# A change to a kernel

A Trainium2 kernel in raw Bass. Each change is traced through the code before it is run; then its result is given, and at the end why.

## The inputs

From the reference program:

~~~python
D_MODEL = 1024
BATCH = 1
SEQ = 512
DEPTH = 2
CHUNK = 64
LEFT_CHUNKS = 8
BAND = LEFT_CHUNKS + 1
N_HEADS = 16
HEAD_DIM = D_MODEL // N_HEADS
D_ATT = N_HEADS * HEAD_DIM
REL_CLIP = 128
N_REL = 2 * REL_CLIP + 1
D_RNN = ((4 * D_MODEL // 3 + 127) // 128) * 128
RNN_BLOCKS = 16
RNN_BLOCK_DIM = D_RNN // RNN_BLOCKS
CONV_WIDTH = 4
LRU_C = 8.0
D_FF = ((8 * D_MODEL // 3 + 127) // 128) * 128
EPS = 1e-6
IN_SPLITS = (D_RNN, 2 * D_RNN, 2 * D_RNN + D_ATT, 2 * D_RNN + 2 * D_ATT,
             2 * D_RNN + 3 * D_ATT, 2 * D_RNN + 3 * D_ATT + D_MODEL)
D_IN = 2 * D_RNN + 3 * D_ATT + 2 * D_MODEL
kernel_name = "hybrid_rglru_chunkattn_macaron"
_drawn_inputs = setup_inputs
def setup_inputs(seed: int = 0) -> dict:
    key = jax.random.key(seed)
    ks = jax.random.split(key, 32)
    nrm = lambda k, shape, scale: jax.random.normal(k, shape, jnp.float32) * scale
    gain = lambda k, shape: 1.0 + 0.02 * jax.random.normal(k, shape, jnp.float32)
    u = jax.random.uniform(ks[9], (DEPTH, D_RNN), jnp.float32, minval=0.9, maxval=0.999)
    a0 = u ** (1.0 / LRU_C)
    return {
        "x": nrm(ks[0], (BATCH, SEQ, D_MODEL), 1.0),
        "norm_ffn1": gain(ks[1], (DEPTH, D_MODEL)),
        "ffn1_w_gate": nrm(ks[2], (DEPTH, D_MODEL, D_FF), D_MODEL ** -0.5),
        "ffn1_w_up": nrm(ks[3], (DEPTH, D_MODEL, D_FF), D_MODEL ** -0.5),
        "ffn1_w_down": nrm(ks[4], (DEPTH, D_FF, D_MODEL), D_FF ** -0.5),
        "norm_mix": gain(ks[5], (DEPTH, D_MODEL)),
        "w_in": nrm(ks[6], (DEPTH, D_MODEL, D_IN), D_MODEL ** -0.5),
        "gate_bias": nrm(ks[7], (DEPTH, 2 * D_MODEL), 0.01),
        "conv_w": nrm(ks[8], (DEPTH, CONV_WIDTH, D_RNN), CONV_WIDTH ** -0.5),
        "conv_b": nrm(ks[10], (DEPTH, D_RNN), 0.01),
        "rg_w_a": nrm(ks[11], (DEPTH, RNN_BLOCKS, RNN_BLOCK_DIM, RNN_BLOCK_DIM), RNN_BLOCK_DIM ** -0.5),
        "rg_b_a": nrm(ks[12], (DEPTH, D_RNN), 0.01),
        "rg_w_x": nrm(ks[13], (DEPTH, RNN_BLOCKS, RNN_BLOCK_DIM, RNN_BLOCK_DIM), RNN_BLOCK_DIM ** -0.5),
        "rg_b_x": nrm(ks[14], (DEPTH, D_RNN), 0.01),
        "rg_lambda": jnp.log(a0) - jnp.log1p(-a0),
        "w_up_a": nrm(ks[15], (DEPTH, D_RNN, D_MODEL), D_RNN ** -0.5),
        "q_gain": gain(ks[16], (DEPTH, HEAD_DIM)),
        "k_gain": gain(ks[17], (DEPTH, HEAD_DIM)),
        "rel_table": nrm(ks[18], (DEPTH, N_HEADS, N_REL), 0.1),
        "w_up_b": nrm(ks[19], (DEPTH, D_ATT, D_MODEL), D_ATT ** -0.5),
        "w_out": nrm(ks[20], (DEPTH, D_MODEL, D_MODEL), D_MODEL ** -0.5),
        "norm_ffn2": gain(ks[21], (DEPTH, D_MODEL)),
        "ffn2_w_gate": nrm(ks[22], (DEPTH, D_MODEL, D_FF), D_MODEL ** -0.5),
        "ffn2_w_up": nrm(ks[23], (DEPTH, D_MODEL, D_FF), D_MODEL ** -0.5),
        "ffn2_w_down": nrm(ks[24], (DEPTH, D_FF, D_MODEL), D_FF ** -0.5),
    }
def setup_inputs(seed=0):
    import zlib
    import numpy as np
    out = dict(_drawn_inputs(seed))
    spreads = {}
    factors = {'norm_ffn1': 4.392,
     'norm_mix': 5.79,
     'gate_bias': 8.0,
     'rg_b_a': 23.293,
     'rg_b_x': 8.0,
     'q_gain': 8.0,
     'k_gain': 8.0,
     'rel_table': 7.362,
     'norm_ffn2': 4.984,
     'conv_b': 3.129}
    for name, (base, spread) in spreads.items():
        noise = np.random.default_rng([zlib.crc32(name.encode()), seed]).standard_normal(out[name].shape)
        drawn = base * np.exp(spread * noise) if base else spread * noise
        out[name] = __import__('jax').numpy.asarray(drawn.astype(out[name].dtype))
    for name, factor in factors.items():
        out[name] = (out[name] * factor).astype(out[name].dtype)
    return out
~~~

## The kernel

This version passes the check below. Parts that the changes do not touch are left out, as marked.

~~~python
from contextlib import ExitStack
import numpy as np
import concourse.bass as bass
from concourse import mybir
F32, F32R = mybir.dt.float32, mybir.dt.float32r
ACT, ALU = mybir.ActivationFunctionType, mybir.AluOpType
P = 128
D, S, DEPTH = 1024, 512, 2
HEADS, HD, CHUNK = 16, 64, 64
REL_CLIP, CONV, LRU_C, EPS = 128, 4, 8.0, 1e-6
RNN = ((4 * D // 3 + P - 1) // P) * P
RB = RNN // 16
FF = ((8 * D // 3 + P - 1) // P) * P
KD, KR, KF, KS = D // P, RNN // P, FF // P, S // P
PAIR = 2 * P
TURNS = FF // PAIR
SLOTS, AHEAD = 4, 3
CW = 4 * PAIR
XR0, YR0, Q0 = 0, RNN, 2 * RNN
K0, V0, G0 = Q0 + D, Q0 + 2 * D, Q0 + 3 * D
BANDS = [(m, g, k) for m in range(KR) for g in range(2) for k in (m - 1, m, m + 1) if 0 <= k < KR]
BPC = CW // P
RG_CHUNKS = -(-len(BANDS) // BPC)
G8 = [(0, 4), (4, 8)]
# ... lines 25 to 27 left out
UP_A = [G11A, G11A, G11B, G11B]
XR_CHUNKS = (KR // 2) * len(G8) + 1
FFN_CHUNKS = TURNS * 4 + (KD // 2) * len(G22)
MIX_CHUNKS = 2 * XR_CHUNKS + RG_CHUNKS + sum(map(len, UP_A)) + 2 * KD + 2 * KD + KD + KD + KD
CHUNKS = 2 * FFN_CHUNKS + MIX_CHUNKS
BEFORE_ATTENTION = FFN_CHUNKS + MIX_CHUNKS - 2 * KD
PAR, NPAR = {}, 0
for _name, _n in (("ffn1", KD), ("mix", KD), ("ffn2", KD), ("gate", 2 * KD), ("conv_w", CONV * KR), ("conv_b", KR),
                  ("b_a", KR), ("b_x", KR), ("lam", KR), ("q_gain", 1), ("k_gain", 1)):
    PAR[_name] = NPAR
    NPAR += _n
RELW = 2 * REL_CLIP + 1
RELPAD = 3 * P - 1
RELROW = 5 * P
TURNED = [(4, 0, KS * P, (0,)), (5, KS * P, KS * P, (1, 3)), (7, 2 * KS * P, 2 * P, (2,))]
HALF_LN2 = 0.5 * float(np.log(2.0))
TINY = 1e-37
PER_TURN = {"hi_made": 4, "lo_made": 4, "chunk_begun": 4, "for_act": 2, "for_dve": 2, "split_hi": 2, "split_lo": 2,
            **{f"bank_read{b}": 1 for b in range(4)}, **{f"raw_loaded{s}": 16 for s in range(SLOTS)}}
PER_LAYER = {
    "hi_made": CHUNKS, "lo_made": CHUNKS, "chunk_begun": CHUNKS, "for_act": 184, "for_dve": 148,
    "square_made": 3 * KD + 2 * KD, "square_used": 3 * KD + 2 * KD, "rstd_made": 3,
    "to_split": 3 * KD + KR + KD, "split_hi": 106, "split_lo": 98,
    "conv_begun": KR, "gated": KR, "tanh_made": KR, "logs_made": KR, "diff_made": KR, "drive_made": KR,
    "conv_step": 2 * KR, "scan_step": 2 * KR, "soft_step": 18, "lam_exp": 1, "decay_made": 1,
    "ga_used": KD, "qk_made": 2 * KD, "qk_rstd": 2 * KD, "band_masked": 1, "q_placed": HEADS + 2,
    "exp_made": HEADS * KS, "prob_made": HEADS * KS, "inv_made": HEADS,
    "bank_read0": 49, "bank_read1": 46, "bank_read2": 56, "bank_read3": 56, "bank_read4": 38, "bank_read5": 38,
    "bank_read6": 30, "bank_read7": 38,
    **{f"raw_loaded{s}": 16 * CHUNKS // SLOTS for s in range(SLOTS)},
    "band_loaded0": 16 * HEADS, "band_loaded1": 16 * HEADS, "par_loaded": 16}
class Count:
    def __init__(self, start):
        self.n, self.loops = start, {}
# ... lines 62 to 71 left out
    def step(self, sem, by=1):
        self.all[self.names[id(sem)]].n += by
    def made(self, sem, by=1):
        self.step(sem, by)
        return by
    def now(self, sem, back=0):
        self.step(sem, -back)
        v = self.all[self.names[id(sem)]].value()
        self.step(sem, back)
        return v
    def next(self, sem, by=1):
        self.step(sem, by)
        return self.now(sem)
    def enter(self, kind, table, reg, first=0):
        self.open[kind] = (table, first, {n: c.n for n, c in self.all.items()})
        for n, c in self.all.items():
            c.loops[kind] = (reg, table.get(n, 0))
            c.n -= first * table.get(n, 0)
    def leave(self, kind, passes):
        table, first, before = self.open.pop(kind)
        for n, c in self.all.items():
            per = table.get(n, 0)
            made = c.n + first * per - before[n]
            assert made in (0, per), (kind, n, made, per)
            c.n = before[n] + made * (passes - first)
            del c.loops[kind]
def trunk(nc, x_in, w_gate1, w_up1, w_down1, w_in, rg_band, w_up_a, w_up_b, w_out, w_gate2, w_up2, w_down2,
          params, rel_rev, out):
    rel_rows = nc.dram_tensor("rel_rows", (DEPTH * HEADS, RELROW), F32)
    rel_band = nc.dram_tensor("rel_band", (DEPTH * HEADS, P, S), F32)
    ctx = ExitStack()
    with ctx:
        def sb(name, shape, dt=F32):
            return ctx.enter_context(nc.sbuf_tensor(name, shape, dt))
        def sem(name):
            return ctx.enter_context(nc.semaphore(name))
        x = sb("x", [P, KD, S])
        h_hi, h_lo = sb("h_hi", [P, KD, S], F32R), sb("h_lo", [P, KD, S], F32R)
        raw = sb("raw", [P, SLOTS, CW])
        whi, wlo = sb("whi", [P, SLOTS, CW], F32R), sb("wlo", [P, SLOTS, CW], F32R)
        tmp = sb("tmp", [P, 2, S])
        square = sb("square", [P, 2, S])
        rstd = square[:, 0, :]
        ident, ones, ones_head = sb("ident", [P, P]), sb("ones", [P, P]), sb("ones_head", [P, P])
        par = sb("par", [P, NPAR])
        decay = sb("decay", [P, 2, KR])
        soft = sb("soft", [P, 4, KR])
# ... lines 119 to 121 left out
        def views(*parts):
            made = []
            with ExitStack() as scope:
                for n, (name, shape, dt) in enumerate(parts):
                    made.append(scope.enter_context(nc.sbuf_tensor(name, shape, dt)))
            return made
        R = KR * S
        act_hi, act_lo, gate, _ = views(("act_hi", [P, KF, S], F32R), ("act_lo", [P, KF, S], F32R),
                                        ("gate", [P, 2, S], F32), ("pad_f", [P, 2048], F32))
# ... lines 131 to 134 left out
        TRI = P * (KS * (KS + 1) // 2)
# ... lines 136 to 148 left out
        ps = ctx.enter_context(nc.psum_tensor("ps", [P, 8, S], F32))
        hi_made, lo_made, chunk_begun = sem("hi_made"), sem("lo_made"), sem("chunk_begun")
        raw_loaded = [sem(f"raw_loaded{s}") for s in range(SLOTS)]
        for_act, for_dve = sem("for_act"), sem("for_dve")
        bank_read = [sem(f"bank_read{b}") for b in range(8)]
        square_made, square_used, rstd_made = sem("square_made"), sem("square_used"), sem("rstd_made")
        to_split, split_hi, split_lo = sem("to_split"), sem("split_hi"), sem("split_lo")
        conv_begun, conv_step, gated, tanh_made = sem("conv_begun"), sem("conv_step"), sem("gated"), sem("tanh_made")
        logs_made, diff_made, drive_made = sem("logs_made"), sem("diff_made"), sem("drive_made")
# ... lines 158 to 161 left out
        band_loaded = [sem(f"band_loaded{n}") for n in range(2)]
        par_loaded = sem("par_loaded")
        counted = {
            "hi_made": hi_made, "lo_made": lo_made, "chunk_begun": chunk_begun, "for_act": for_act,
            "for_dve": for_dve, "square_made": square_made, "square_used": square_used, "rstd_made": rstd_made,
            "to_split": to_split, "split_hi": split_hi, "split_lo": split_lo, "conv_begun": conv_begun,
            "conv_step": conv_step, "gated": gated, "tanh_made": tanh_made, "logs_made": logs_made,
# ... lines 169 to 172 left out
            **{f"bank_read{b}": bank_read[b] for b in range(8)},
            **{f"raw_loaded{s}": raw_loaded[s] for s in range(SLOTS)},
            **{f"band_loaded{n}": band_loaded[n] for n in range(2)}}
        par_free = sem("par_free")
        x_loaded, rel_loaded, rel_padded, rel_stored, consts_made = (
            sem("x_loaded"), sem("rel_loaded"), sem("rel_padded"), sem("rel_stored"), sem("consts_made"))
        out_made, out_stored = sem("out_made"), sem("out_stored")
        STARTS = {"lo_made": SLOTS}
        def counts(**starts):
            return Counts(counted, {**STARTS, **starts})
        def mix_bank(n):
            return 2 + n % 6
        XR_T, RG_T, YR_T, UA_T, G_T, QK_T, V_T, UB_T, OUT_T = np.cumsum(
# ... lines 186 to 188 left out
        def _(sp):
            C = counts(lo_made=0)
# ... lines 191 to 198 left out
            def rows(w, kt):
                return w.rearrange("l (k p) n -> p (l k) n", p=P)
            def pairs(w, kt, l, col, n_pairs, groups):
                v_ = rows(w, kt)
                for j in range(n_pairs):
                    for a, b in (groups[j] if isinstance(groups[0], list) else groups):
                        load(v_[:, bass.ds(l * kt + a, b - a), col + j * PAIR:col + (j + 1) * PAIR], (b - a, PAIR))
            def ffn(w_gate, w_up, w_down, l):
                g_, u_ = rows(w_gate, KD), rows(w_up, KD)
                with sp.Fori(0, TURNS) as i:
                    C.enter("turn", PER_TURN, i)
                    for w in (g_, u_):
                        for a, b in G8:
                            load(w[:, bass.ds(l * KD + a, 4), bass.ds(i * PAIR, PAIR)], (4, PAIR))
                    C.leave("turn", TURNS)
                pairs(w_down, KF, l, 0, KD // 2, G22)
            sp.dma_start(x_tok[:, :, :], x_in.rearrange("b (t p) d -> p (b t) d", p=P)).then_inc(x_loaded, 16)
            sp.dma_start(rel_t[:, RELPAD:RELPAD + RELW], rel_rev).then_inc(rel_loaded, 16)
            with sp.Fori(0, DEPTH) as l:
                C.enter("layer", PER_LAYER, l)
                sp.wait_ge(par_free, l + 1)
                sp.dma_start(par[:, :].rearrange("p (a n) -> p a n", a=1),
                             params.rearrange("l p n -> p l n")[:, bass.ds(l, 1), :]).then_inc(par_loaded, 16)
                ffn(w_gate1, w_up1, w_down1, l)
                win = rows(w_in, KD)
# ... lines 224 to 262 left out
        def _(pool):
            C = counts()
# ... lines 265 to 307 left out
        def _(act):
            C = counts()
            place = [0]
            def ring(n=1):
                for _ in range(n):
                    s = place[0] % SLOTS
                    place[0] += 1
                    act.wait_ge(chunk_begun, C.next(chunk_begun))
                    act.wait_ge(raw_loaded[s], C.next(raw_loaded[s], 16))
                    nc.scalar.activation(whi[:, s, :], raw[:, s, :], ACT.Copy).then_inc(hi_made, C.made(hi_made))
            def col(name, j=0):
                return par[:, PAR[name] + j:PAR[name] + j + 1]
            def read(b, dst, func, **how):
                act.wait_ge(for_act, C.next(for_act))
                nc.scalar.activation(dst, ps[:, b, :], func, **how).then_inc(bank_read[b], C.made(bank_read[b]))
            def hi_of(dst, src):
                act.wait_ge(to_split, C.next(to_split))
                nc.scalar.activation(dst, src, ACT.Copy).then_inc(split_hi, C.made(split_hi))
            def squared(t, src):
                act.wait_ge(square_used, C.next(square_used))
                nc.scalar.activation(square[:, t % 2, :], src, ACT.Square).then_inc(square_made, C.made(square_made))
            def summed(ahead):
                C.step(square_used, ahead)
                act.wait_ge(square_used, C.now(square_used))
                C.step(square_used, -ahead)
            def norm():
                act.preload_act_table_set("natural_log_exp_and_others")
                summed(2)
                nc.scalar.activation(rstd, ps[:, 0, :], ACT.Ln, scale=1.0 / D, bias=EPS
                    ).then_inc(bank_read[0], C.made(bank_read[0]))
                act.wait_ge(bank_read[0], C.now(bank_read[0]))
                nc.scalar.activation(rstd, rstd, ACT.Exp, scale=-0.5).then_inc(rstd_made, C.made(rstd_made))
                for t in range(KD):
                    hi_of(h_hi[:, t, :], tmp[:, t % 2, :])
            def ffn():
                with act.Fori(0, TURNS) as i:
                    C.enter("turn", PER_TURN, i)
                    ring(2)
                    for m in range(2):
                        read(m, gate[:, m, :], ACT.Silu)
                    ring(2)
                    for m in range(2):
                        C.step(bank_read[2 + m])
                        act.wait_ge(bank_read[2 + m], C.now(bank_read[2 + m]))
                        nc.scalar.activation(
                            act_hi[:, :, :].rearrange("p k s -> p (k s)")[:, bass.ds((i * 2 + m) * S, S)],
                            tmp[:, m, :], ACT.Copy).then_inc(split_hi, C.made(split_hi))
                    C.leave("turn", TURNS)
                for j in range(KD // 2):
                    ring(len(G22))
                    for t in (2 * j, 2 * j + 1):
                        C.step(bank_read[4 + t % 4])
                        act.wait_ge(bank_read[4 + t % 4], C.now(bank_read[4 + t % 4]))
                        squared(t, x[:, t, :])
            act.wait_ge(rel_padded, 1)
            act.dma_start(rel_rows[:, :], rel_t[:, :]).then_inc(rel_stored, 16)
            act.wait_ge(rel_stored, 16)
            act.dma_start(rel_band[:, :, :], bass.AP(rel_rows, P - 1, [[RELROW, DEPTH * HEADS], [-1, P], [1, S]])
                          ).then_inc(rel_stored, 16)
            for t in range(KD):
                C.step(bank_read[t])
                act.wait_ge(bank_read[t], C.now(bank_read[t]))
                squared(t, x[:, t, :])
            ring(AHEAD)
            with act.Fori(0, DEPTH) as l:
                C.enter("layer", PER_LAYER, l)
                C.step(par_loaded, 16)
                norm()
                C.step(soft_step, 2)
                act.wait_ge(soft_step, C.now(soft_step))
                nc.scalar.activation(soft[:, 1, :], soft[:, 1, :], ACT.Exp, scale=-1.0
                    ).then_inc(lam_exp, C.made(lam_exp))
                C.step(soft_step, 16)
                ffn()
                norm()
                def conv_init(t):
                    act.wait_ge(for_act, C.next(for_act))
                    nc.scalar.activation(
                        u[:, t, :], ps[:, mix_bank(XR_T + t), :], ACT.Identity,
                        scale=col("conv_w", (CONV - 1) * KR + t), bias=col("conv_b", t)
                            ).then_inc(conv_begun, C.made(conv_begun))
                    C.step(bank_read[mix_bank(XR_T + t)])
# ... lines 390 to 437 left out
                def gelu(t):
                    read(mix_bank(YR_T + t), y[:, t, :], ACT.Gelu_apprx_tanh)
# ... lines 440 to 517 left out
                for t in range(KD):
                    if t % 2 == 0:
                        ring(2)
                    C.step(bank_read[mix_bank(OUT_T + t)])
                    act.wait_ge(bank_read[mix_bank(OUT_T + t)], C.now(bank_read[mix_bank(OUT_T + t)]))
                    squared(t, x[:, t, :])
                norm()
                ffn()
                C.leave("layer", DEPTH)
            for t in range(KS):
                act.wait_ge(for_act, C.next(for_act))
                nc.scalar.activation(y_tok[:, t, 0:S], ps[:, 2 * t, :], ACT.Copy).then_inc(out_made, 1)
        @block.vector
        def _(dve):
            C = counts(square_used=2)
            def col(name, j=0):
                return par[:, PAR[name] + j:PAR[name] + j + 1]
            def lo_of(dst, src, hi):
                dve.wait_ge(split_hi, C.next(split_hi))
                nc.vector.tensor_tensor(dst, src, hi.bitcast(F32), ALU.subtract).then_inc(split_lo, C.made(split_lo))
            def added(t):
                dve.wait_ge(square_made, C.next(square_made, 2 if t == 1 else 1))
                if t > 1:
                    dve.wait_ge(square_used, C.now(square_used))
                nc.vector.tensor_tensor(square[:, t % 2, :], square[:, t % 2, :], square[:, (t + 1) % 2, :],
                                        ALU.add).then_inc(square_used, C.made(square_used))
            def squares_behind(t):
                if 2 <= t < KD - 1:
                    added(t - 1)
                if t == KD - 2:
                    added(t)
                if t == KD - 1:
                    C.step(square_made)
                    C.step(square_used, 2)
            def norm(name):
                C.step(bank_read[0])
                dve.wait_ge(rstd_made, C.next(rstd_made))
                def scaled(t):
                    nc.vector.scalar_tensor_tensor(
                        tmp[:, t % 2, :], x[:, t, :], col(name, t), rstd, ALU.mult, ALU.mult
                            ).then_inc(to_split, C.made(to_split))
                scaled(0)
                scaled(1)
                for t in range(KD):
                    lo_of(h_lo[:, t, :], tmp[:, t % 2, :], h_hi[:, t, :])
                    if t + 2 < KD:
                        dve.wait_ge(split_lo, C.now(split_lo))
                        scaled(t + 2)
            def ffn():
                with dve.Fori(0, TURNS) as i:
                    C.enter("turn", PER_TURN, i)
                    for m in range(2):
                        C.step(bank_read[m])
                        dve.wait_ge(bank_read[m], C.now(bank_read[m]))
                        dve.wait_ge(split_lo, C.now(split_lo, 1 - m))
                        dve.wait_ge(for_dve, C.next(for_dve))
                        nc.vector.tensor_tensor(tmp[:, m, :], ps[:, 2 + m, :], gate[:, m, :],
                                                                     ALU.mult
                            ).then_inc(bank_read[2 + m], C.made(bank_read[2 + m]))
                    for m in range(2):
                        at = bass.ds((i * 2 + m) * S, S)
                        lo_of(act_lo[:, :, :].rearrange("p k s -> p (k s)")[:, at], tmp[:, m, :],
                              act_hi[:, :, :].rearrange("p k s -> p (k s)")[:, at])
                    C.leave("turn", TURNS)
                for t in range(KD):
                    dve.wait_ge(for_dve, C.next(for_dve))
                    nc.vector.scalar_tensor_tensor(
                        x[:, t, :], ps[:, 4 + t % 4, :], 0.5, x[:, t, :], ALU.mult, ALU.add
                            ).then_inc(bank_read[4 + t % 4], C.made(bank_read[4 + t % 4]))
                    squares_behind(t)
            dve.wait_ge(rel_loaded, 16)
            nc.vector.tensor_copy(rel_t[:, 0:RELPAD],
                                  rel_t[:, RELPAD:RELPAD + 1].to_broadcast([DEPTH * HEADS, RELPAD])
                                  ).then_inc(rel_padded, 1)
            for t in range(KD):
                dve.wait_ge(for_dve, C.next(for_dve))
                nc.vector.tensor_copy(x[:, t, :], ps[:, t, :]).then_inc(bank_read[t], C.made(bank_read[t]))
                squares_behind(t)
            with dve.Fori(0, DEPTH) as l:
                C.enter("layer", PER_LAYER, l)
                dve.wait_ge(par_loaded, C.next(par_loaded, 16))
                lam = par[:, PAR["lam"]:PAR["lam"] + KR]
                neg, z, c, e = (soft[:, n, :] for n in range(4))
                nc.vector.tensor_scalar(neg, lam, -1.0, None, ALU.mult).then_inc(soft_step, C.made(soft_step))
                dve.wait_ge(soft_step, C.now(soft_step))
                nc.vector.tensor_tensor(z, neg, lam, ALU.max).then_inc(soft_step, C.made(soft_step))
                norm("ffn1")
                dve.wait_ge(lam_exp, C.next(lam_exp))
                nc.vector.tensor_scalar(c, z, 2.0, None, ALU.add).then_inc(soft_step, C.made(soft_step))
                dve.wait_ge(soft_step, C.now(soft_step))
                nc.vector.reciprocal(c, c).then_inc(soft_step, C.made(soft_step))
# ... lines 609 to 628 left out
                dve.wait_ge(soft_step, C.now(soft_step))
                nc.vector.tensor_scalar(qg[:, :], col("q_gain"), HD ** -0.5, None, ALU.mult
                    ).then_inc(decay_made, C.made(decay_made))
                ffn()
                norm("mix")
                def conv(t):
                    b = mix_bank(XR_T + t)
                    dve.wait_ge(conv_begun, C.next(conv_begun))
# ... lines 637 to 770 left out
                for t in range(KD):
                    b = mix_bank(OUT_T + t)
                    dve.wait_ge(for_dve, C.next(for_dve))
                    nc.vector.tensor_tensor(x[:, t, :], ps[:, b, :], x[:, t, :], ALU.add
                                            ).then_inc(bank_read[b], C.made(bank_read[b]))
                    squares_behind(t)
                norm("ffn2")
                nc.vector.memset(soft[:, 0, :], 0.0).then_inc(par_free, 1)
                ffn()
                C.leave("layer", DEPTH)
            for t in range(KS):
                dve.wait_ge(for_dve, C.next(for_dve))
                nc.vector.tensor_copy(y_tok[:, t, S:D], ps[:, 2 * t + 1, :]).then_inc(out_made, 1)
        @block.tensor
        def _(pe):
            C = counts()
            place = [0]
            begun = [True]
            def chunk():
                s = place[0] % SLOTS
                place[0] += 1
                pe.wait_ge(lo_made, C.next(lo_made))
                begun[0] = False
                return s
            def product(b, w_hi, w_lo, x_hi, x_lo, start, stop):
                ins = pe.matmul(ps[:, b, :], w_hi, x_lo, start=start, stop=False)
                if not begun[0]:
                    ins.then_inc(chunk_begun, C.made(chunk_begun))
                    begun[0] = True
                pe.matmul(ps[:, b, :], w_hi, x_hi, start=False, stop=False)
                return pe.matmul(ps[:, b, :], w_lo, x_hi, start=False, stop=stop)
            def columns(s, at, m):
                return whi[:, s, at + m * P:at + (m + 1) * P], wlo[:, s, at + m * P:at + (m + 1) * P]
            def pair(groups, kt, banks, hi, lo, ready, wait):
                for g, (a, z) in enumerate(groups):
                    s = chunk()
                    for m, b in enumerate(banks):
                        if g == 0:
                            pe.wait_ge(bank_read[b], C.now(bank_read[b]))
                        for kk in range(a, z):
                            if wait and m == 0:
                                pe.wait_ge(split_lo, C.next(split_lo))
                            ins = product(b, *columns(s, (kk - a) * PAIR, m), hi[:, kk, :], lo[:, kk, :],
                                          kk == 0, kk == kt - 1)
                        if g == len(groups) - 1:
                            ins.then_inc(ready, C.made(ready))
                            C.step(bank_read[b])
            def single(b, hi, lo, ready):
                s = chunk()
                pe.wait_ge(bank_read[b], C.now(bank_read[b]))
                for kk in range(KD):
                    ins = product(b, *columns(s, kk * P, 0), hi[:, kk, :], lo[:, kk, :], kk == 0, kk == KD - 1)
                ins.then_inc(ready, C.made(ready))
                C.step(bank_read[b])
            def summed():
                pe.wait_ge(square_made, C.next(square_made, KD))
                pe.wait_ge(bank_read[0], C.now(bank_read[0]))
                for n in range(2):
                    pe.matmul(ps[:, 0, :], ones[:, :], square[:, n, :], start=n == 0, stop=n == 1
                              ).then_inc(square_used, 1)
                C.step(bank_read[0])
            def ffn():
                def turn(wait):
                    for w in range(2):
                        pair(G8, KD, (2 * w, 2 * w + 1), h_hi, h_lo, for_dve if w else for_act,
                             wait and w == 0)
                turn(True)
                with pe.Fori(1, TURNS) as i:
                    C.enter("turn", PER_TURN, i, 1)
                    turn(False)
                    C.leave("turn", TURNS)
                for j in range(KD // 2):
                    pair(G22, KF, (4 + 2 * (j % 2), 5 + 2 * (j % 2)), act_hi, act_lo, for_dve, j == 0)
                summed()
            pe.wait_ge(consts_made, 5)
            pe.wait_ge(x_loaded, 16)
            for t in range(KD):
                for n in range(KS):
                    ins = pe.transpose(ps[:, t, n * P:(n + 1) * P], x_tok[:, n, t * P:(t + 1) * P], ident[:, :])
                ins.then_inc(for_dve, C.made(for_dve))
                C.step(bank_read[t])
            summed()
            with pe.Fori(0, DEPTH) as l:
                C.enter("layer", PER_LAYER, l)
                ffn()
                for t in range(0, KR - 1, 2):
                    pair(G8, KD, (mix_bank(XR_T + t), mix_bank(XR_T + t + 1)), h_hi, h_lo, for_act, t == 0)
                single(mix_bank(XR_T + KR - 1), h_hi, h_lo, for_act)
                seen = 0
# ... lines 860 to 958 left out
                    pair(G8, KD, (mix_bank(UB_T + t), mix_bank(UB_T + t + 1)), h_hi, h_lo, for_dve, False)
                for t in range(0, KD, 2):
                    pair(G8, KD, (mix_bank(OUT_T + t), mix_bank(OUT_T + t + 1)), m_hi, m_lo, for_dve, t == 0)
                summed()
                ffn()
                C.leave("layer", DEPTH)
            for b in range(1, 8):
# ... lines 966 to 972 left out
def tri(i):
    return P * (i * (i + 1) // 2)
def kernel(**inputs):
    import concourse.bacc as bacc
    from concourse.bass_utils import run_bass_kernel_spmd as run
    a = {n: np.ascontiguousarray(v) for n, v in inputs.items()}
    def tiles(v):
        return v.reshape(DEPTH, -1, P).transpose(0, 2, 1)
    conv = a["conv_w"].reshape(DEPTH, CONV * RNN)
    params = np.concatenate(
        [tiles(a[n]) for n in ("norm_ffn1", "norm_mix", "norm_ffn2", "gate_bias")] + [tiles(conv)]
        + [tiles(a[n]) for n in ("conv_b", "rg_b_a", "rg_b_x", "rg_lambda")]
        + [np.concatenate([a[n], a[n]], axis=1)[:, :, None] for n in ("q_gain", "k_gain")], axis=2)
    band = np.zeros((DEPTH, P, len(BANDS) * P), np.float32)
# ... lines 987 to 994 left out
    rel = a["rel_table"][:, :, ::-1].reshape(DEPTH * HEADS, RELW)
    arrays = {
        "x": a["x"], "w_gate1": a["ffn1_w_gate"], "w_up1": a["ffn1_w_up"], "w_down1": a["ffn1_w_down"],
        "w_in": a["w_in"], "rg_band": band, "w_up_a": a["w_up_a"], "w_up_b": a["w_up_b"], "w_out": a["w_out"],
        "w_gate2": a["ffn2_w_gate"], "w_up2": a["ffn2_w_up"], "w_down2": a["ffn2_w_down"], "params": params,
        "rel_rev": rel,
    }
    arrays = {f"in_{n}": np.ascontiguousarray(v) for n, v in arrays.items()}
    nc = bacc.Bacc("TRN2", target_bir_lowering=False, num_devices=1)
    args = [nc.dram_tensor(n, v.shape, mybir.dt.from_np(v.dtype), kind="ExternalInput").ap()
            for n, v in arrays.items()]
    args.append(nc.dram_tensor("out", (1, S, D), F32, kind="ExternalOutput").ap())
# ... lines 1007 to 1009 left out
~~~

## The check

Each version is built for the chip and then run in the instruction-level simulator with its race detector on. The run must end, and the outputs must be finite and agree with the reference within bounds. A version can fail by a data race, a semaphore race, a deadlock, NaN or inf, wrong values, a read of memory that it has not written, or a refusal by the build. The simulator fills memory that was never written with NaN and refuses most reads of bytes that still belong to an earlier tile.

## Change 1, to the kernel above

~~~diff
--- before.py
+++ after.py
@@ -32,7 +32,7 @@
 CHUNKS = 2 * FFN_CHUNKS + MIX_CHUNKS
 BEFORE_ATTENTION = FFN_CHUNKS + MIX_CHUNKS - 2 * KD
 PAR, NPAR = {}, 0
-for _name, _n in (("ffn1", KD), ("mix", KD), ("ffn2", KD), ("gate", 2 * KD), ("conv_w", CONV * KR), ("conv_b", KR),
+for _name, _n in (("ffn1_next", KD), ("mix", KD), ("ffn2", KD), ("gate", 2 * KD), ("conv_w", CONV * KR), ("conv_b", KR),
                   ("b_a", KR), ("b_x", KR), ("lam", KR), ("q_gain", 1), ("k_gain", 1)):
     PAR[_name] = NPAR
     NPAR += _n
@@ -42,17 +42,18 @@
 TURNED = [(4, 0, KS * P, (0,)), (5, KS * P, KS * P, (1, 3)), (7, 2 * KS * P, 2 * P, (2,))]
 HALF_LN2 = 0.5 * float(np.log(2.0))
 TINY = 1e-37
-PER_TURN = {"hi_made": 4, "lo_made": 4, "chunk_begun": 4, "for_act": 2, "for_dve": 2, "split_hi": 2, "split_lo": 2,
+PER_TURN = {"hi_made": 4, "lo_made": 4, "chunk_begun": 4, "for_dve": 4, "silu_made": 2, "to_split": 2,
+            "split_hi": 2, "split_lo": 2,
             **{f"bank_read{b}": 1 for b in range(4)}, **{f"raw_loaded{s}": 16 for s in range(SLOTS)}}
 PER_LAYER = {
-    "hi_made": CHUNKS, "lo_made": CHUNKS, "chunk_begun": CHUNKS, "for_act": 184, "for_dve": 148,
+    "hi_made": CHUNKS, "lo_made": CHUNKS, "chunk_begun": CHUNKS, "for_act": 140, "for_dve": 192, "silu_made": 4 * TURNS,
     "square_made": 3 * KD + 2 * KD, "square_used": 3 * KD + 2 * KD, "rstd_made": 3,
-    "to_split": 3 * KD + KR + KD, "split_hi": 106, "split_lo": 98,
+    "to_split": 3 * KD + 4 * TURNS + KR + KD, "split_hi": 106, "split_lo": 98,
     "conv_begun": KR, "gated": KR, "tanh_made": KR, "logs_made": KR, "diff_made": KR, "drive_made": KR,
     "conv_step": 2 * KR, "scan_step": 2 * KR, "soft_step": 18, "lam_exp": 1, "decay_made": 1,
     "ga_used": KD, "qk_made": 2 * KD, "qk_rstd": 2 * KD, "band_masked": 1, "q_placed": HEADS + 2,
     "exp_made": HEADS * KS, "prob_made": HEADS * KS, "inv_made": HEADS,
-    "bank_read0": 49, "bank_read1": 46, "bank_read2": 56, "bank_read3": 56, "bank_read4": 38, "bank_read5": 38,
+    "bank_read0": 47, "bank_read1": 46, "bank_read2": 56, "bank_read3": 56, "bank_read4": 40, "bank_read5": 38,
     "bank_read6": 30, "bank_read7": 38,
     **{f"raw_loaded{s}": 16 * CHUNKS // SLOTS for s in range(SLOTS)},
     "band_loaded0": 16 * HEADS, "band_loaded1": 16 * HEADS, "par_loaded": 16}
@@ -96,7 +97,7 @@
             c.n = before[n] + made * (passes - first)
             del c.loops[kind]
 def trunk(nc, x_in, w_gate1, w_up1, w_down1, w_in, rg_band, w_up_a, w_up_b, w_out, w_gate2, w_up2, w_down2,
-          params, rel_rev, out):
+          params, rel_rev, first_gain, out):
     rel_rows = nc.dram_tensor("rel_rows", (DEPTH * HEADS, RELROW), F32)
     rel_band = nc.dram_tensor("rel_band", (DEPTH * HEADS, P, S), F32)
     ctx = ExitStack()
@@ -112,6 +113,7 @@
         tmp = sb("tmp", [P, 2, S])
         square = sb("square", [P, 2, S])
         rstd = square[:, 0, :]
+        gain0 = sb("gain0", [P, KD])
         ident, ones, ones_head = sb("ident", [P, P]), sb("ones", [P, P]), sb("ones_head", [P, P])
         par = sb("par", [P, NPAR])
         decay = sb("decay", [P, 2, KR])
@@ -151,6 +153,7 @@
         raw_loaded = [sem(f"raw_loaded{s}") for s in range(SLOTS)]
         for_act, for_dve = sem("for_act"), sem("for_dve")
         bank_read = [sem(f"bank_read{b}") for b in range(8)]
+        silu_made = sem("silu_made")
         square_made, square_used, rstd_made = sem("square_made"), sem("square_used"), sem("rstd_made")
         to_split, split_hi, split_lo = sem("to_split"), sem("split_hi"), sem("split_lo")
         conv_begun, conv_step, gated, tanh_made = sem("conv_begun"), sem("conv_step"), sem("gated"), sem("tanh_made")
@@ -162,7 +165,7 @@
         band_loaded = [sem(f"band_loaded{n}") for n in range(2)]
         par_loaded = sem("par_loaded")
         counted = {
-            "hi_made": hi_made, "lo_made": lo_made, "chunk_begun": chunk_begun, "for_act": for_act,
+            "hi_made": hi_made, "lo_made": lo_made, "chunk_begun": chunk_begun, "for_act": for_act, "silu_made": silu_made,
             "for_dve": for_dve, "square_made": square_made, "square_used": square_used, "rstd_made": rstd_made,
             "to_split": to_split, "split_hi": split_hi, "split_lo": split_lo, "conv_begun": conv_begun,
             "conv_step": conv_step, "gated": gated, "tanh_made": tanh_made, "logs_made": logs_made,
@@ -173,7 +176,7 @@
             **{f"bank_read{b}": bank_read[b] for b in range(8)},
             **{f"raw_loaded{s}": raw_loaded[s] for s in range(SLOTS)},
             **{f"band_loaded{n}": band_loaded[n] for n in range(2)}}
-        par_free = sem("par_free")
+        par_free, gain_loaded = sem("par_free"), sem("gain_loaded")
         x_loaded, rel_loaded, rel_padded, rel_stored, consts_made = (
             sem("x_loaded"), sem("rel_loaded"), sem("rel_padded"), sem("rel_stored"), sem("consts_made"))
         out_made, out_stored = sem("out_made"), sem("out_stored")
@@ -213,6 +216,7 @@
                     C.leave("turn", TURNS)
                 pairs(w_down, KF, l, 0, KD // 2, G22)
             sp.dma_start(x_tok[:, :, :], x_in.rearrange("b (t p) d -> p (b t) d", p=P)).then_inc(x_loaded, 16)
+            sp.dma_start(gain0[:, :], first_gain).then_inc(gain_loaded, 16)
             sp.dma_start(rel_t[:, RELPAD:RELPAD + RELW], rel_rev).then_inc(rel_loaded, 16)
             with sp.Fori(0, DEPTH) as l:
                 C.enter("layer", PER_LAYER, l)
@@ -330,56 +334,60 @@
                 C.step(square_used, ahead)
                 act.wait_ge(square_used, C.now(square_used))
                 C.step(square_used, -ahead)
-            def norm():
+            def rstd_from(b):
                 act.preload_act_table_set("natural_log_exp_and_others")
                 summed(2)
-                nc.scalar.activation(rstd, ps[:, 0, :], ACT.Ln, scale=1.0 / D, bias=EPS
-                    ).then_inc(bank_read[0], C.made(bank_read[0]))
-                act.wait_ge(bank_read[0], C.now(bank_read[0]))
+                nc.scalar.activation(rstd, ps[:, b, :], ACT.Ln, scale=1.0 / D, bias=EPS
+                                     ).then_inc(bank_read[b], C.made(bank_read[b]))
+                act.wait_ge(bank_read[b], C.now(bank_read[b]))
                 nc.scalar.activation(rstd, rstd, ACT.Exp, scale=-0.5).then_inc(rstd_made, C.made(rstd_made))
-                for t in range(KD):
+            def renewed(t, b, to_ffn):
+                C.step(bank_read[b])
+                if to_ffn:
                     hi_of(h_hi[:, t, :], tmp[:, t % 2, :])
-            def ffn():
+                else:
+                    act.wait_ge(bank_read[b], C.now(bank_read[b]))
+                squared(t, x[:, t, :])
+            def ffn(to_ffn):
                 with act.Fori(0, TURNS) as i:
                     C.enter("turn", PER_TURN, i)
                     ring(2)
                     for m in range(2):
-                        read(m, gate[:, m, :], ACT.Silu)
+                        C.step(bank_read[m])
+                        act.wait_ge(bank_read[m], C.now(bank_read[m]))
+                        nc.scalar.activation(gate[:, m, :], gate[:, m, :], ACT.Silu
+                                             ).then_inc(silu_made, C.made(silu_made))
                     ring(2)
                     for m in range(2):
                         C.step(bank_read[2 + m])
-                        act.wait_ge(bank_read[2 + m], C.now(bank_read[2 + m]))
-                        nc.scalar.activation(
-                            act_hi[:, :, :].rearrange("p k s -> p (k s)")[:, bass.ds((i * 2 + m) * S, S)],
-                            tmp[:, m, :], ACT.Copy).then_inc(split_hi, C.made(split_hi))
+                        hi_of(act_hi[:, :, :].rearrange("p k s -> p (k s)")[:, bass.ds((i * 2 + m) * S, S)],
+                              tmp[:, m, :])
                     C.leave("turn", TURNS)
                 for j in range(KD // 2):
                     ring(len(G22))
                     for t in (2 * j, 2 * j + 1):
-                        C.step(bank_read[4 + t % 4])
-                        act.wait_ge(bank_read[4 + t % 4], C.now(bank_read[4 + t % 4]))
-                        squared(t, x[:, t, :])
+                        renewed(t, 4 + t % 4, to_ffn)
             act.wait_ge(rel_padded, 1)
             act.dma_start(rel_rows[:, :], rel_t[:, :]).then_inc(rel_stored, 16)
             act.wait_ge(rel_stored, 16)
+            ring(AHEAD)
+            for t in range(KD):
+                renewed(t, t, True)
             act.dma_start(rel_band[:, :, :], bass.AP(rel_rows, P - 1, [[RELROW, DEPTH * HEADS], [-1, P], [1, S]])
                           ).then_inc(rel_stored, 16)
-            for t in range(KD):
-                C.step(bank_read[t])
-                act.wait_ge(bank_read[t], C.now(bank_read[t]))
-                squared(t, x[:, t, :])
-            ring(AHEAD)
             with act.Fori(0, DEPTH) as l:
                 C.enter("layer", PER_LAYER, l)
                 C.step(par_loaded, 16)
-                norm()
+                rstd_from(4)
                 C.step(soft_step, 2)
                 act.wait_ge(soft_step, C.now(soft_step))
                 nc.scalar.activation(soft[:, 1, :], soft[:, 1, :], ACT.Exp, scale=-1.0
                     ).then_inc(lam_exp, C.made(lam_exp))
                 C.step(soft_step, 16)
-                ffn()
-                norm()
+                ffn(False)
+                rstd_from(0)
+                for t in range(KD):
+                    hi_of(h_hi[:, t, :], tmp[:, t % 2, :])
                 def conv_init(t):
                     act.wait_ge(for_act, C.next(for_act))
                     nc.scalar.activation(
@@ -518,11 +526,9 @@
                 for t in range(KD):
                     if t % 2 == 0:
                         ring(2)
-                    C.step(bank_read[mix_bank(OUT_T + t)])
-                    act.wait_ge(bank_read[mix_bank(OUT_T + t)], C.now(bank_read[mix_bank(OUT_T + t)]))
-                    squared(t, x[:, t, :])
-                norm()
-                ffn()
+                    renewed(t, mix_bank(OUT_T + t), True)
+                rstd_from(4)
+                ffn(True)
                 C.leave("layer", DEPTH)
             for t in range(KS):
                 act.wait_ge(for_act, C.next(for_act))
@@ -549,6 +555,19 @@
                 if t == KD - 1:
                     C.step(square_made)
                     C.step(square_used, 2)
+            def renewed(t, gain, first=False):
+                if t >= 2 or not first:
+                    dve.wait_ge(split_lo, C.now(split_lo))
+                nc.vector.tensor_scalar(tmp[:, t % 2, :], x[:, t, :], gain, None, ALU.mult
+                                        ).then_inc(to_split, C.made(to_split))
+                if t >= 1:
+                    lo_of(h_lo[:, t - 1, :], tmp[:, (t - 1) % 2, :], h_hi[:, t - 1, :])
+                if t >= 2:
+                    added(t - 1)
+                if t == KD - 1:
+                    lo_of(h_lo[:, t, :], tmp[:, t % 2, :], h_hi[:, t, :])
+                    C.step(square_made)
+                    C.step(square_used, 2)
             def norm(name):
                 C.step(bank_read[0])
                 dve.wait_ge(rstd_made, C.next(rstd_made))
@@ -563,17 +582,23 @@
                     if t + 2 < KD:
                         dve.wait_ge(split_lo, C.now(split_lo))
                         scaled(t + 2)
-            def ffn():
+            def ffn(gain):
                 with dve.Fori(0, TURNS) as i:
                     C.enter("turn", PER_TURN, i)
                     for m in range(2):
-                        C.step(bank_read[m])
-                        dve.wait_ge(bank_read[m], C.now(bank_read[m]))
+                        dve.wait_ge(for_dve, C.next(for_dve))
+                        nc.vector.tensor_tensor(gate[:, m, :], ps[:, m, :], rstd, ALU.mult
+                                                ).then_inc(bank_read[m], C.made(bank_read[m]))
+                    for m in range(2):
                         dve.wait_ge(split_lo, C.now(split_lo, 1 - m))
                         dve.wait_ge(for_dve, C.next(for_dve))
-                        nc.vector.tensor_tensor(tmp[:, m, :], ps[:, 2 + m, :], gate[:, m, :],
-                                                                     ALU.mult
-                            ).then_inc(bank_read[2 + m], C.made(bank_read[2 + m]))
+                        nc.vector.tensor_tensor(tmp[:, m, :], ps[:, 2 + m, :], rstd, ALU.mult
+                                                ).then_inc(bank_read[2 + m], C.made(bank_read[2 + m]))
+                    for m in range(2):
+                        dve.wait_ge(silu_made, C.next(silu_made))
+                        dve.wait_ge(bank_read[2 + m], C.now(bank_read[2 + m]))
+                        nc.vector.tensor_tensor(tmp[:, m, :], tmp[:, m, :], gate[:, m, :], ALU.mult
+                                                ).then_inc(to_split, C.made(to_split))
                     for m in range(2):
                         at = bass.ds((i * 2 + m) * S, S)
                         lo_of(act_lo[:, :, :].rearrange("p k s -> p (k s)")[:, at], tmp[:, m, :],
@@ -583,16 +608,22 @@
                     dve.wait_ge(for_dve, C.next(for_dve))
                     nc.vector.scalar_tensor_tensor(
                         x[:, t, :], ps[:, 4 + t % 4, :], 0.5, x[:, t, :], ALU.mult, ALU.add
-                            ).then_inc(bank_read[4 + t % 4], C.made(bank_read[4 + t % 4]))
-                    squares_behind(t)
+                        ).then_inc(bank_read[4 + t % 4], C.made(bank_read[4 + t % 4]))
+                    if gain is None:
+                        squares_behind(t)
+                    else:
+                        dve.wait_ge(bank_read[4 + t % 4], C.now(bank_read[4 + t % 4]))
+                        renewed(t, col(gain, t))
             dve.wait_ge(rel_loaded, 16)
             nc.vector.tensor_copy(rel_t[:, 0:RELPAD],
                                   rel_t[:, RELPAD:RELPAD + 1].to_broadcast([DEPTH * HEADS, RELPAD])
                                   ).then_inc(rel_padded, 1)
+            dve.wait_ge(gain_loaded, 16)
             for t in range(KD):
                 dve.wait_ge(for_dve, C.next(for_dve))
                 nc.vector.tensor_copy(x[:, t, :], ps[:, t, :]).then_inc(bank_read[t], C.made(bank_read[t]))
-                squares_behind(t)
+                dve.wait_ge(bank_read[t], C.now(bank_read[t]))
+                renewed(t, gain0[:, t:t + 1], True)
             with dve.Fori(0, DEPTH) as l:
                 C.enter("layer", PER_LAYER, l)
                 dve.wait_ge(par_loaded, C.next(par_loaded, 16))
@@ -601,7 +632,8 @@
                 nc.vector.tensor_scalar(neg, lam, -1.0, None, ALU.mult).then_inc(soft_step, C.made(soft_step))
                 dve.wait_ge(soft_step, C.now(soft_step))
                 nc.vector.tensor_tensor(z, neg, lam, ALU.max).then_inc(soft_step, C.made(soft_step))
-                norm("ffn1")
+                C.step(bank_read[4])
+                dve.wait_ge(rstd_made, C.next(rstd_made))
                 dve.wait_ge(lam_exp, C.next(lam_exp))
                 nc.vector.tensor_scalar(c, z, 2.0, None, ALU.add).then_inc(soft_step, C.made(soft_step))
                 dve.wait_ge(soft_step, C.now(soft_step))
@@ -629,7 +661,7 @@
                 dve.wait_ge(soft_step, C.now(soft_step))
                 nc.vector.tensor_scalar(qg[:, :], col("q_gain"), HD ** -0.5, None, ALU.mult
                     ).then_inc(decay_made, C.made(decay_made))
-                ffn()
+                ffn(None)
                 norm("mix")
                 def conv(t):
                     b = mix_bank(XR_T + t)
@@ -773,10 +805,12 @@
                     dve.wait_ge(for_dve, C.next(for_dve))
                     nc.vector.tensor_tensor(x[:, t, :], ps[:, b, :], x[:, t, :], ALU.add
                                             ).then_inc(bank_read[b], C.made(bank_read[b]))
-                    squares_behind(t)
-                norm("ffn2")
+                    dve.wait_ge(bank_read[b], C.now(bank_read[b]))
+                    renewed(t, col("ffn2", t))
+                C.step(bank_read[4])
+                dve.wait_ge(rstd_made, C.next(rstd_made))
+                ffn("ffn1_next")
                 nc.vector.memset(soft[:, 0, :], 0.0).then_inc(par_free, 1)
-                ffn()
                 C.leave("layer", DEPTH)
             for t in range(KS):
                 dve.wait_ge(for_dve, C.next(for_dve))
@@ -801,7 +835,7 @@
                 return pe.matmul(ps[:, b, :], w_lo, x_hi, start=False, stop=stop)
             def columns(s, at, m):
                 return whi[:, s, at + m * P:at + (m + 1) * P], wlo[:, s, at + m * P:at + (m + 1) * P]
-            def pair(groups, kt, banks, hi, lo, ready, wait):
+            def pair(groups, kt, banks, hi, lo, ready, wait, behind=None):
                 for g, (a, z) in enumerate(groups):
                     s = chunk()
                     for m, b in enumerate(banks):
@@ -815,6 +849,8 @@
                         if g == len(groups) - 1:
                             ins.then_inc(ready, C.made(ready))
                             C.step(bank_read[b])
+                    if behind:
+                        behind(g)
             def single(b, hi, lo, ready):
                 s = chunk()
                 pe.wait_ge(bank_read[b], C.now(bank_read[b]))
@@ -822,26 +858,23 @@
                     ins = product(b, *columns(s, kk * P, 0), hi[:, kk, :], lo[:, kk, :], kk == 0, kk == KD - 1)
                 ins.then_inc(ready, C.made(ready))
                 C.step(bank_read[b])
-            def summed():
+            def summed(b):
                 pe.wait_ge(square_made, C.next(square_made, KD))
-                pe.wait_ge(bank_read[0], C.now(bank_read[0]))
+                pe.wait_ge(bank_read[b], C.now(bank_read[b]))
                 for n in range(2):
-                    pe.matmul(ps[:, 0, :], ones[:, :], square[:, n, :], start=n == 0, stop=n == 1
+                    pe.matmul(ps[:, b, :], ones[:, :], square[:, n, :], start=n == 0, stop=n == 1
                               ).then_inc(square_used, 1)
-                C.step(bank_read[0])
+                C.step(bank_read[b])
             def ffn():
-                def turn(wait):
-                    for w in range(2):
-                        pair(G8, KD, (2 * w, 2 * w + 1), h_hi, h_lo, for_dve if w else for_act,
-                             wait and w == 0)
-                turn(True)
+                pair(G8, KD, (0, 1), h_hi, h_lo, for_dve, True, lambda g: g == 0 and summed(4))
+                pair(G8, KD, (2, 3), h_hi, h_lo, for_dve, False)
                 with pe.Fori(1, TURNS) as i:
                     C.enter("turn", PER_TURN, i, 1)
-                    turn(False)
+                    pair(G8, KD, (0, 1), h_hi, h_lo, for_dve, False)
+                    pair(G8, KD, (2, 3), h_hi, h_lo, for_dve, False)
                     C.leave("turn", TURNS)
                 for j in range(KD // 2):
                     pair(G22, KF, (4 + 2 * (j % 2), 5 + 2 * (j % 2)), act_hi, act_lo, for_dve, j == 0)
-                summed()
             pe.wait_ge(consts_made, 5)
             pe.wait_ge(x_loaded, 16)
             for t in range(KD):
@@ -849,10 +882,10 @@
                     ins = pe.transpose(ps[:, t, n * P:(n + 1) * P], x_tok[:, n, t * P:(t + 1) * P], ident[:, :])
                 ins.then_inc(for_dve, C.made(for_dve))
                 C.step(bank_read[t])
-            summed()
             with pe.Fori(0, DEPTH) as l:
                 C.enter("layer", PER_LAYER, l)
                 ffn()
+                summed(0)
                 for t in range(0, KR - 1, 2):
                     pair(G8, KD, (mix_bank(XR_T + t), mix_bank(XR_T + t + 1)), h_hi, h_lo, for_act, t == 0)
                 single(mix_bank(XR_T + KR - 1), h_hi, h_lo, for_act)
@@ -959,7 +992,6 @@
                     pair(G8, KD, (mix_bank(UB_T + t), mix_bank(UB_T + t + 1)), h_hi, h_lo, for_dve, False)
                 for t in range(0, KD, 2):
                     pair(G8, KD, (mix_bank(OUT_T + t), mix_bank(OUT_T + t + 1)), m_hi, m_lo, for_dve, t == 0)
-                summed()
                 ffn()
                 C.leave("layer", DEPTH)
             for b in range(1, 8):
@@ -980,7 +1012,7 @@
         return v.reshape(DEPTH, -1, P).transpose(0, 2, 1)
     conv = a["conv_w"].reshape(DEPTH, CONV * RNN)
     params = np.concatenate(
-        [tiles(a[n]) for n in ("norm_ffn1", "norm_mix", "norm_ffn2", "gate_bias")] + [tiles(conv)]
+        [tiles(a_) for a_ in (np.roll(a["norm_ffn1"], -1, axis=0), a["norm_mix"], a["norm_ffn2"], a["gate_bias"])] + [tiles(conv)]
         + [tiles(a[n]) for n in ("conv_b", "rg_b_a", "rg_b_x", "rg_lambda")]
         + [np.concatenate([a[n], a[n]], axis=1)[:, :, None] for n in ("q_gain", "k_gain")], axis=2)
     band = np.zeros((DEPTH, P, len(BANDS) * P), np.float32)
@@ -997,7 +1029,7 @@
         "x": a["x"], "w_gate1": a["ffn1_w_gate"], "w_up1": a["ffn1_w_up"], "w_down1": a["ffn1_w_down"],
         "w_in": a["w_in"], "rg_band": band, "w_up_a": a["w_up_a"], "w_up_b": a["w_up_b"], "w_out": a["w_out"],
         "w_gate2": a["ffn2_w_gate"], "w_up2": a["ffn2_w_up"], "w_down2": a["ffn2_w_down"], "params": params,
-        "rel_rev": rel,
+        "rel_rev": rel, "first_gain": tiles(a["norm_ffn1"])[0],
     }
     arrays = {f"in_{n}": np.ascontiguousarray(v) for n, v in arrays.items()}
     nc = bacc.Bacc("TRN2", target_bir_lowering=False, num_devices=1)
~~~

### Trace

1. Hunks in order.
- `PAR`: "ffn1" renamed "ffn1_next".
- `PER_TURN`, `PER_LAYER`: `silu_made` added; `for_act`, `for_dve`, `to_split`, `bank_read0` and `bank_read4` altered.
- `trunk` signature, `gain0` [128, 8] (32 bytes per partition), `silu_made` and its entry in `counted`, `gain_loaded`.
- SP: DMA of `first_gain` into `gain0`.
- ACT: `norm` becomes `rstd_from(b)` plus `renewed`; SiLU works in place on `gate`; `hi_of` serves `act_hi`; `ring(AHEAD)` comes before the first squares; the `rel_band` DMA comes after them.
- DVE: `renewed`; `ffn(gain)` multiplies by `rstd`; the layer start drops `norm("ffn1")`; the OUT loop uses `renewed`; the `par_free` memset moves behind `ffn`.
- PE: `pair(..., behind)`, `summed(b)` into bank 4 inside `ffn`, and `summed(0)` before the mix.
- Host: `np.roll` of `norm_ffn1`, and the array `first_gain`.

2. Counts. FF = 2816, so KF = 22 and TURNS = 11; two ffns make 22 turns. `for_act` loses 44 (184 to 140) and `for_dve` gains 44 (148 to 192). `silu_made` is 44. `to_split` loses nothing: three sets of KD remain (OUT, ffn1's following mix norm, ffn2's tail), plus 44 from the turns. `bank_read0` had three norm reads per layer and now has one: 49 to 47. `bank_read4` gains two: 38 to 40. `split_hi` keeps 106. The constants agree.

3. Who writes `gain0`? SP loads it and DVE holds `dve.wait_ge(gain_loaded, 16)` before its first use. The host gives `tiles(...)[0]`, shape [128, 8], which matches. The row rolled by -1 puts layer 1's gain in layer 0's `par`, where `col("ffn1_next", t)` reads it. In layer 1 the result is unused, though finite. This place is sound.

4. Is leaving `rstd` out of `h_hi`/`h_lo` right arithmetically? `rstd` is equal on all partitions (`ones` matmul) and varies by token column, so scaling both products by `rstd` after the matmul gives the same values. Gate: bank times `rstd`, then SiLU. Up: bank times `rstd`, then times `gate`. That matches.

5. Can the squares pipeline stall on itself? `added(1)` comes in `renewed(2)`, after `lo_of` for tile 1. ACT does hi 2, then `squared(2)`, which needs `added(1)`. DVE reaches that with only hi 1 and squares 0 and 1 behind it. At t = 7 DVE does the scale of tile 7, lo 6, `added(6)`, then lo 7; ACT supplies hi 6, square 6, hi 7, square 7. No cycle inside this pipeline, provided ACT actually arrives at `renewed`.

6. `summed(4)` runs after group 0 of the first pair. It waits for `square_made` by KD and for bank 4. The squares need only DVE and ACT, and ACT's `rstd_from(4)` waits on `square_used`. ACT is three chunks ahead, so group 1 has its chunk even while ACT sits in `rstd_from`. Bank 4 is free of the open groups in banks 0 and 1, so its `start` clears no bits of theirs; the Trainium skill's PSUM page limits the clear to the output's own bank.

7. Is `rstd`, an alias of `square[:, 0, :]`, overwritten while a turn still reads it? The next write is `squared(0, ...)` in the down projection. In `ffn(None)` ACT first waits for `bank_read[4]`, incremented by a DVE instruction behind all turns. In `ffn("ffn1_next")`, `hi_of` waits for the `to_split` of `renewed(0)`. Both follow the `silu_made`/`bank_read` chain of the last turn, so the reads are over.

8. The moved `par_free`. `renewed(t, col(gain, t))` reads `par` until the end of ffn2, so the memset now stands after `ffn("ffn1_next")`. Data safety is kept. Does anything before that memset depend on what SP does after its wait? SP's layer body opens with `sp.wait_ge(par_free, l + 1)`, then loads `par`, then calls `ffn(w_gate1, ...)`, which issues the layer's first weight chunks. So no weight chunk of layer 1 is loaded before `par_free` reaches 2.

9. How far does ACT reach? It calls `ring(AHEAD)` with AHEAD = 3 before the layer loop, and `PER_LAYER` requires exactly CHUNKS rings per layer (`"hi_made": CHUNKS`, asserted by `leave`). At the end of layer 0 ACT has thus made 3 + CHUNKS rings, and its last three are chunks 0, 1 and 2 of layer 1. A chunk of CW = 4 * PAIR holds at most 4 of the 22 row tiles, so `len(G22)` is at least 6, and those three rings fall in the `ring(len(G22))` call for j = 3 of ffn2.

10. ACT's order there is `ring(len(G22))` first, then `renewed(6, ...)` and `renewed(7, ...)`. The fourth-from-last ring passes; the next executes `act.wait_ge(raw_loaded[s], C.next(raw_loaded[s], 16))` for a chunk of layer 1. SP has not issued it, since it stands at `par_free >= 2`.

11. Can DVE get to the memset without ACT? Tile 6: PE delivers bank 6, as its chunks of j = 3 were all ringed. DVE updates x, scales into `tmp[:, 0, :]`, does `lo_of` for tile 5 (hi made in j = 2) and `added(5)`. Tile 7: scale into `tmp[:, 1, :]`, then `lo_of(h_lo[:, 6, :], ...)`, which waits on `split_hi` for tile 6. Only ACT's `hi_of` in `renewed(6, ...)` gives it, and that lies behind the blocked ring. So DVE never reaches the memset.

12. The cycle is: ACT waits for `raw_loaded` from SP; SP waits for `par_free` from DVE; DVE waits for `split_hi` from ACT. Before the change the memset stood before `ffn()`, which released SP earlier. The initial credit of `par_free` is in left-out lines. Layer 0 requires at least 1; the one printed increment per layer and the wait `l + 1` fit a credit of exactly 1. Only a surplus credit would open the cycle, and no printed line gives one.

13. Remaining places. The PE tail waits from bank 1 on. Bank 0 was last read by DVE in turn 10, ordered before PE by the `split_lo` waits of the down projection at j = 0. The early `ring(AHEAD)` needs only SP loads of layer 0 and the first counts of `chunk_begun`, which depend on the initial credits. The `rel_band` DMA still follows `rel_stored >= 16`. The left-out `load` and `kernel` lines are not judged.

14. Weighing: no race or value fault was found, while steps 8 to 12 give a three-engine cycle at the end of layer 0, met on every schedule. The forecast is a hang in the last down-projection pair of ffn2 in layer 0, with the unseen starting value of `par_free` as the one reservation.

Verdict before the run: it deadlocks (chance of passing: 5 in 100).

### Result

The version deadlocked.

~~~text
DeadlockException: Deadlock detected!
simulate(): machine quiescent with 8 timeline(s) still parked — deadlock:
  Core 0: ACT waits for SP, SP waits for DVE, DVE waits for ACT.
  The program has branches, so an instruction said to be still to come may never run.
  Core 0: ACT is stuck at I-4235 (Activation, kernel.py:321): raw_loaded0 (Sem103) is 944 and must be >= 960. SP I-92 (DMACopy, kernel.py:201) adds 16 on each pass of its loop, and SP is stuck in that loop at I-12080; 39 more instructions would add to it.
  Core 0: SP is stuck at I-12080 (FusedRegOps, just before kernel.py:224): par_free (Sem146) is 1 and must be >= 2. DVE I-6215 (Memset, kernel.py:813) would add 1, but comes 6 instructions after I-6205, where DVE is stuck.
  Core 0: DVE is stuck at I-6205 (TensorTensor, kernel.py:543): split_hi (Sem122) is 112 and must be >= 113. ACT I-1867 (Activation, kernel.py:329) adds 1 on each pass of its loop, and ACT is stuck in that loop at I-4235; 65 more instructions would add to it.
  Core 0: PL is stuck at I-1705 (TensorTensor, kernel.py:284): hi_made (Sem100) is 236 and must be >= 237. ACT I-1810 (Activation, kernel.py:321) adds 1 on each pass of its loop, and ACT is stuck in that loop at I-4235; 155 more instructions would add to it.
  Core 0: PE is stuck at I-12327 (FusedRegOps, just before kernel.py:830): lo_made (Sem101) is 240 and must be >= 241. PL I-1558 (TensorTensor, kernel.py:284) adds 1 on each pass of its 
~~~

## Trying a fix

Steps 8 to 12 found this cycle: ACT needs `raw_loaded0` at 960, SP needs `par_free` at 2, DVE needs `split_hi` at 113. `par_free` at 1 confirms one credit. The gains must leave `par` before `ffn`, so that the release can stand there.

~~~diff
--- before.py
+++ after.py
@@ -614,5 +614,5 @@
                     else:
                         dve.wait_ge(bank_read[4 + t % 4], C.now(bank_read[4 + t % 4]))
-                        renewed(t, col(gain, t))
+                        renewed(t, gain[:, t:t + 1])
             dve.wait_ge(rel_loaded, 16)
             nc.vector.tensor_copy(rel_t[:, 0:RELPAD],
@@ -810,6 +810,8 @@
                 C.step(bank_read[4])
                 dve.wait_ge(rstd_made, C.next(rstd_made))
-                ffn("ffn1_next")
-                nc.vector.memset(soft[:, 0, :], 0.0).then_inc(par_free, 1)
+                nc.vector.tensor_copy(gain0[:, :], par[:, PAR["ffn1_next"]:PAR["ffn1_next"] + KD]
+                                      ).then_inc(par_free, 1)
+                dve.wait_ge(par_free, l + 2)
+                ffn(gain0)
                 C.leave("layer", DEPTH)
             for t in range(KS):
~~~

The copy ends DVE's use of `par` and raises `par_free` to `l + 2` before `ffn`, so SP can load the chunks that ACT rings early. `gain0` is idle by then, and the wait orders the copy before its readers. No space or per-layer count changes. The wait relies on the single credit seen in the message. The remaining risk is a fault in layer 1 or the output tail, which the stalled run never reached. Chance of passing: 88 in 100.

The patched version passed the check.

The run confirms that the build and the check accept the patch; the patched version was not run on a chip. It cures the fault: `par` is released after its last printed DVE read, and the late gain stays. Given up is one extra DVE wait. Holding ACT's last three rings behind `renewed(7, ...)` would likely also open the cycle, at the cost of lookahead, so the try's "must leave `par` before `ffn`" is too strong.

## Why change 1 failed

The rule comes from the code: SP may refill `par` only at `sp.wait_ge(par_free, l + 1)`, and layer 1's weight loads come after that wait. Before the change the memset stood ahead of `ffn()`, whose tail read no gain from `par`, so SP was released before ACT's lookahead reached the next layer.

A chip would hang too: the Trainium skill's page on debugging hangs names unsatisfiable semaphore waits as a cause. No chip run was made.

The trace in hindsight. The forecast was right. Steps 8 to 12 decided it, and they hold.

Steps 12 and 14 left open the starting value of `par_free`, which is set in left-out lines. The message settles it: the value is 1 after SP passed layer 0's wait and before any memset, so the credit was exactly 1. The stall of SP at `par_free` also bears out step 8 despite the left-out body of `load`. Step 13 named no second fault, and its early `ring(AHEAD)` did not block, since ACT reached the end of layer 0. The patched version passed, so no second fault showed in layer 1 or the output tail.

To carry over. When a release of a buffer is moved later, list what the released engine issues behind its wait, and check whether another engine's lookahead needs any of it before the new release point.
